# A change to a kernel

A Trainium2 kernel in Tile. Each change is traced through the code before it is run; then its result is given, and at the end why.

## The inputs

From the reference program:

~~~python
D_MODEL = 1024
BATCH = 1
SEQ = 1024
DEPTH = 1
DEC_BATCH = 8
DEC_SEQ = 8
PAST_LEN = 8192
PAGE_SIZE = 128
BRANCH_W = D_MODEL // 2
N_BRANCH = 3
N_POOL_GROUPS = 4
POOL_WINDOWS = (2, 4, 8, 16)
POOL_GROUP_W = BRANCH_W // N_POOL_GROUPS
POOL_BUF = max(POOL_WINDOWS) - 1
CONV_WIDTH = 31
CONV_BUF = CONV_WIDTH - 1
N_MEM = 256
N_XHEADS = 4
XHEAD_DIM = BRANCH_W // N_XHEADS
N_IN_SLICES = 7
IN_COLS = N_IN_SLICES * BRANCH_W + N_BRANCH * D_MODEL
EPS = 1e-6
kernel_name = "hybrid_pool_conv_memattn_decoder_step"
_drawn_inputs = setup_inputs
def setup_inputs(seed: int = 0) -> dict:
    key = jax.random.key(seed)
    ks = jax.random.split(key, 24)
    f = jnp.float32
    W = BRANCH_W
    nrm = lambda k, shape, s: jax.random.normal(k, shape, f) * s
    return {
        "x_prompt": nrm(ks[0], (BATCH, SEQ, D_MODEL), 1.0),
        "x_sample": nrm(ks[1], (DEC_BATCH, DEC_SEQ, D_MODEL), 1.0),
        "state_pool": nrm(ks[2], (DEPTH, DEC_BATCH, POOL_BUF, W), 1.0),
        "state_conv": nrm(ks[3], (DEPTH, DEC_BATCH, CONV_BUF, W), 0.5),
        "cache_mem_k": nrm(ks[4], (DEPTH, DEC_BATCH, N_MEM, N_XHEADS, XHEAD_DIM), 1.0),
        "cache_mem_v": nrm(ks[5], (DEPTH, DEC_BATCH, N_MEM, N_XHEADS, XHEAD_DIM), 1.0),
        "mem_prompt": nrm(ks[6], (BATCH, N_MEM, D_MODEL), 1.0),
        "norm_pre": 1.0 + nrm(ks[7], (DEPTH, D_MODEL), 0.05),
        "norm_post": 1.0 + nrm(ks[8], (DEPTH, D_MODEL), 0.05),
        "mem_norm": 1.0 + nrm(ks[9], (DEPTH, D_MODEL), 0.05),
        "w_mem_kv": nrm(ks[10], (DEPTH, D_MODEL, 2 * W), D_MODEL ** -0.5),
        "w_in": nrm(ks[11], (DEPTH, D_MODEL, IN_COLS), D_MODEL ** -0.5),
        "pool_w": nrm(ks[12], (DEPTH, N_POOL_GROUPS, POOL_GROUP_W, POOL_GROUP_W), POOL_GROUP_W ** -0.5),
        "pool_scale": 1.0 + nrm(ks[13], (DEPTH, W), 0.1),
        "conv_w": nrm(ks[14], (DEPTH, CONV_WIDTH, W), CONV_WIDTH ** -0.5),
        "conv_b": nrm(ks[15], (DEPTH, W), 0.02),
        "conv_ln_g": 1.0 + nrm(ks[16], (DEPTH, W), 0.05),
        "conv_ln_b": nrm(ks[17], (DEPTH, W), 0.02),
        "w_branch": nrm(ks[18], (DEPTH, N_BRANCH, W, D_MODEL), W ** -0.5),
        "w_out": nrm(ks[19], (DEPTH, D_MODEL, D_MODEL), D_MODEL ** -0.5),
    }
def setup_inputs(seed=0):
    import zlib
    import numpy as np
    out = dict(_drawn_inputs(seed))
    spreads = {}
    factors = {'conv_b': 3.39, 'conv_ln_b': 7.128}
    for name, (base, spread) in spreads.items():
        noise = np.random.default_rng([zlib.crc32(name.encode()), seed]).standard_normal(out[name].shape)
        drawn = base * np.exp(spread * noise) if base else spread * noise
        out[name] = __import__('jax').numpy.asarray(drawn.astype(out[name].dtype))
    for name, factor in factors.items():
        out[name] = (out[name] * factor).astype(out[name].dtype)
    return out
~~~

## The kernel

This version passes the check below.

~~~python
import concourse.bass as bass
import concourse.tile as tile
from concourse import mybir
from concourse.masks import make_identity
from concourse._compat import with_exitstack
F32 = mybir.dt.float32
F16 = mybir.dt.float16
AF = mybir.ActivationFunctionType
ALU = mybir.AluOpType
AX = mybir.AxisListType
P = 128
D = 1024
KT = D // P
S = 1024
DB = 8
DS = 8
NS = DB * DS
T = S + NS
W = 512
WT = W // P
NMEM = 256
H = 4
HD = 128
WINS = (2, 4, 8, 16)
PB = 15
CW = 31
CB = CW - 1
EPS = 1e-6
TOK = [(0, 364), (364, 364), (728, 360)]
HALF = S // 2
NQ = 20
LN_AT = 39
LDPR = (9, 3)
NWS = 7
RATES = [(1.1, 2.2), (1, 1.4), (0.9, 1), (1, 1.2), (2.3, 1.4), (1.1, 1.8), (0.8, 0.9), (1.3, 0.2), (0.8, 1)]
CONV_PINNED = 1
WAIT = "wait"
WS = 16.0
GATE0 = 7 * W
@with_exitstack
def hybrid_layer_kernel(ctx, tc, i, o):
    nc = tc.nc
    cst = ctx.enter_context(tc.tile_pool(name="cst", bufs=1))
    sb = ctx.enter_context(tc.tile_pool(name="sb", bufs=1))
    psp = ctx.enter_context(tc.tile_pool(name="psp", bufs=4, space=bass.MemoryType.PSUM))
    cnt = [0]
    def nm(p):
        cnt[0] += 1
        return f"{p}{cnt[0]}"
    def pm():
        return psp.tile([P, 512], F32, tag="pm", bufs=4, name=nm("pm"))
    def pb():
        return psp.tile([P, 512], F32, tag="pb", bufs=4, name=nm("pb"))
    def Q(shape, dt=F32):
        return sb.tile(shape, dt, tag="Q", bufs=NQ, name=nm("q"))
    def half(shape=(P, HALF), dt=F32):
        return sb.tile(list(shape), dt, tag="half", bufs=5, name=nm("h"))
    def tiny(shape, dt=F32):
        return sb.tile(shape, dt, tag="tiny", bufs=24, name=nm("t"))
    def hilo(src, hi, lo, scale=1.0, eng=None):
        nc.scalar.activation(hi, src, AF.Copy, scale=scale)
        if isinstance(scale, float) and scale == 1.0:
            (eng or nc.vector).tensor_tensor(lo, src, hi, ALU.subtract)
        else:
            nc.vector.scalar_tensor_tensor(lo, src, scale, hi, ALU.mult, ALU.subtract)
    def mm3(out, wx, start=True, stop=True, partial=False, pinned=False):
        n = len(wx)
        for j, (wh, wl, xh, xl) in enumerate(wx):
            ins = nc.tensor.matmul(out, wh, xh, start=start and j == 0, stop=False, skip_group_check=partial)
            if pinned and j == 0:
                tc.keep_in_program_order(ins)
            nc.tensor.matmul(out, wh, xl, start=False, stop=False, skip_group_check=partial)
            nc.tensor.matmul(out, wl, xh, start=False, stop=stop and j == n - 1, skip_group_check=partial)
    jobs, rest = [], []
    conv_q = []
    def job_step():
        for queue in (jobs, rest):
            for _ in range(len(queue)):
                if not queue:
                    break
                g = queue.pop(0)
                try:
                    said = next(g)
                except StopIteration:
                    continue
                queue.insert(1, g)
                if said is not WAIT:
                    return
    def drain_jobs():
        while jobs or rest:
            job_step()
    ready = {}
    def until(what, bi):
        def f():
            while ready.get((what, bi), 0) < WT:
                job_step()
        return f
    def now(what, bi, n=1):
        ready[what, bi] = ready.get((what, bi), 0) + n
    def conv_step(n):
        for _ in range(min(n, len(conv_q))):
            conv_q.pop(0)()
    ident = cst.tile([P, P], F32, name="ident")
    make_identity(nc, ident)
    ones = cst.tile([P, P], F32, name="ones")
    nc.gpsimd.memset(ones, 1.0)
    meanw = cst.tile([P, P], F32, name="meanw")
    nc.gpsimd.memset(meanw, 1.0 / W)
    eps = cst.tile([P, 1], F32, name="eps")
    nc.gpsimd.memset(eps, EPS)
    nc.scalar.activation(tiny([P, 1]), eps, AF.Sqrt)
    def newton(s, v, shape, sc=1.0):
        p, n = shape
        r = tiny([P, n])[:p]
        nc.vector.reciprocal(r, s)
        t = tiny([P, n])[:p]
        if n == 1:
            nc.vector.scalar_tensor_tensor(t, r, v, r, ALU.mult, ALU.mult)
        else:
            nc.vector.tensor_tensor(t, r, r, ALU.mult)
            nc.vector.tensor_tensor(t, t, v, ALU.mult)
        nc.vector.tensor_scalar(t, t, -0.5, 1.5, ALU.mult, ALU.add)
        nc.vector.scalar_tensor_tensor(r, r, sc, t, ALU.mult, ALU.mult)
        return r
    def rstd_of(ss, inv_n, sc=1.0):
        p, n = ss.shape
        s = tiny([P, n])[:p]
        nc.scalar.activation(s, ss, AF.Sqrt, scale=inv_n, bias=eps[:p])
        v = tiny([P, n])[:p]
        nc.vector.tensor_scalar(v, ss, inv_n, EPS, ALU.mult, ALU.add)
        return newton(s, v, (p, n), sc)
    def load(src, rows, eng=None):
        x = Q([P, D])
        (eng or nc.sync).dma_start(out=x[:rows], in_=src)
        return x[:rows]
    def rstds(xs):
        ss = tiny([P, len(xs)])[: xs[0].shape[0]]
        for t, x in enumerate(xs):
            nc.scalar.activation(junk[: x.shape[0]], x, AF.Square, accum_out=ss[:, t : t + 1])
        return rstd_of(ss, 1.0 / D)
    BO = cst.tile([P, 7, 2, 4, HALF], F16, name="BO")
    junk = BO[:, 6].rearrange("p a k n -> p (a k n)")[:, : 2 * D].bitcast(F32)
    xt = [load(i["x_prompt"][0, t * P : (t + 1) * P, :], P) for t in range(2)]
    gpr = half((8, P))
    nc.sync.dma_start(out=gpr, in_=i["norm_pre"].rearrange("a (r c) -> (a r) c", c=P))
    xt += [load(i["x_prompt"][0, t * P : (t + 1) * P, :], P) for t in range(2, 4)]
    raw0 = {}
    def new_ws():
        return sb.tile([P, 2, 4, P], F16, tag="ws", bufs=NWS, name=nm("ws"))
    def new_raw():
        return sb.tile([P, 4, 2 * P], F32, tag="raw", bufs=4, name=nm("raw"))
    def load_pair(kh, c0):
        raw = new_raw()
        src = i["w_in"][0, kh * HALF : (kh + 1) * HALF, c0 : c0 + 2 * P]
        nc.sync.dma_start(out=raw, in_=src.rearrange("(k p) c -> p k c", p=P))
        return raw
    FIRST = 3 * W
    xt += [load(i["x_prompt"][0, t * P : (t + 1) * P, :], P) for t in range(4, 8)]
    raw0 = [load_pair(kh, FIRST) for kh in range(2)]
    xt += [load(i["x_prompt"][0, t * P : (t + 1) * P, :], P) for t in range(8, 8)]
    xs = load(i["x_sample"].rearrange("b s d -> (b s) d"), NS)
    mems = [load(i["mem_prompt"][0, t * P : (t + 1) * P, :], P) for t in range(2)]
    par = half((P, P))
    rows = [("mem_norm", 8), ("pool_scale", 4), ("conv_b", 4), ("conv_ln_g", 4), ("conv_ln_b", 4)]
    r0 = 0
    for name, n in rows:
        nc.sync.dma_start(out=par[r0 : r0 + n, :], in_=i[name].rearrange("a (r c) -> (a r) c", c=P))
        r0 += n
    cwr = half((CW * WT, P))
    nc.sync.dma_start(out=cwr, in_=i["conv_w"].rearrange("a j (r c) -> (a j r) c", c=P))
    B11, B21, B22, T1, T2, T3, T4 = range(7)
    BS = cst.tile([P, 2, KT, NS], F16, name="BS")
    g_pre = cst.tile([P, KT], F32, name="g_pre")
    def scale_x(xs, r, act):
        for t, x in enumerate(xs):
            if act:
                nc.scalar.activation(x, x, AF.Copy, scale=r[:, t : t + 1])
            else:
                nc.vector.tensor_scalar(x, x, r[:, t : t + 1], None, ALU.mult)
    def flip(k, t, bank=pb):
        p = bank()
        for c, x in enumerate(xt[4 * t : 4 * t + 4]):
            nc.tensor.transpose(p[:, c * P : (c + 1) * P], x[:, k * P : (k + 1) * P], ident)
        return p, g_pre[:, k : k + 1]
    def bo(n, k):
        return BO[:, n, 0, k, :], BO[:, n, 1, k, :]
    sg0, mem = {}, {}
    def startup():
        p = pb()
        nc.tensor.transpose(p[:, :KT], gpr, ident[:KT, :KT])
        nc.vector.tensor_copy(g_pre, p[:, :KT])
        w0 = [new_ws() for _ in range(4)]
        hx = [Q([P, 2, HALF]) for _ in range(4)]
        def first_w(j):
            hilo(raw0[j // 2][:, :, (j % 2) * P : (j % 2 + 1) * P], w0[j][:, 0], w0[j][:, 1], WS)
        r = rstds(xt[0:4])
        ps = [flip(k, 0, pb if k < 4 else pm) for k in range(KT - 1)]
        dg = half()
        for t in range(4):
            nc.vector.tensor_scalar(dg[:, t * P : (t + 1) * P], ident, r[:, t : t + 1], None, ALU.mult)
        p = pm()
        for t in range(4):
            nc.tensor.matmul(p[:, t * P : (t + 1) * P], ones, dg[:, t * P : (t + 1) * P], start=True, stop=True)
        rb = half()
        nc.scalar.activation(rb, p, AF.Copy)
        ps.append(flip(KT - 1, 0))
        first_w(0)
        rs_ = []
        for k in range(KT):
            p, gk = ps[k]
            f = hx[k % 4][:, k // 4, :]
            nc.vector.scalar_tensor_tensor(f, p, gk, rb, ALU.mult, ALU.mult)
            hilo(f, *bo(B11 if k < 4 else B21, k % 4), eng=nc.gpsimd if k % 2 else None)
            if k == 2:
                first_w(2)
            if k in (3, 7):
                rs_.append(rstds(xt[k + 1 - k // 4 * 2 : k + 3 - k // 4 * 2]))
        xs_r = rstds([xs])
        mem["r"] = rstds(mems)
        sg0.update({r: Q([P, T]) for r in range(2)})
        def first(r, t0, ops):
            p = pm()
            for kh in range(2):
                w, n = w0[2 * kh + r], ops[kh]
                mm3(p, [(w[:, 0, k, :], w[:, 1, k, :], n(k)[0], n(k)[1]) for k in range(4)], kh == 0, kh == 1)
            nc.scalar.activation(sg0[r][:, t0 : t0 + HALF], p, AF.Sigmoid, scale=1.0 / WS)
        first(0, 0, [lambda k: bo(B11, k), lambda k: bo(B21, k)])
        scale_x(xt[4:6], rs_[0], True)
        scale_x(xt[6:8], rs_[1], False)
        first_w(1)
        first_w(3)
        b12 = [Q([P, 2, 2, HALF], F16) for _ in range(2)]
        tq = [Q([P, 2, HALF]) for _ in range(4)]
        def second_half(k):
            p, gk = flip(k, 1)
            nc.vector.scalar_tensor_tensor(tq[k][:, 0], p, gk, hx[k][:, 0], ALU.mult, ALU.subtract)
            hilo(p, b12[k // 2][:, 0, k % 2], b12[k // 2][:, 1, k % 2], gk)
            p, gk = flip(k + 4, 1)
            nc.vector.scalar_tensor_tensor(tq[k][:, 1], p, gk, tq[k][:, 0], ALU.mult, ALU.subtract)
            hilo(p, *bo(B22, k), gk)
            hilo(tq[k][:, 0], *bo(T1, k), eng=nc.gpsimd)
        second_half(0)
        yield
        first(1, 0, [lambda k: bo(B11, k), lambda k: bo(B21, k)])
        yield
        for k in range(1, 4):
            second_half(k)
            yield
        for k in range(4):
            hilo(tq[k][:, 1], *bo(T2, k))
        for r in range(2):
            first(r, HALF, [lambda k: (b12[k // 2][:, 0, k % 2], b12[k // 2][:, 1, k % 2]), lambda k: bo(B22, k)])
            for k in (2 * r, 2 * r + 1):
                t3, t4 = half(), half()
                nc.gpsimd.tensor_tensor(t3, tq[k][:, 1], hx[k][:, 0], ALU.subtract)
                nc.gpsimd.tensor_tensor(t4, hx[k][:, 1], tq[k][:, 1], ALU.subtract)
                hilo(t3, *bo(T3, k))
                hilo(t4, *bo(T4, k), eng=nc.gpsimd)
            if r:
                break
            nc.vector.tensor_scalar(xs, xs, xs_r, None, ALU.mult)
            p = pb()
            for k in range(KT):
                nc.tensor.transpose(p[:, k * NS : (k + 1) * NS], xs[:, k * P : (k + 1) * P], ident[:NS, :NS])
            hs_ = half()
            nc.vector.tensor_tensor(
                hs_.rearrange("p (k n) -> p k n", k=KT), p.rearrange("p (k n) -> p k n", k=KT),
                g_pre.unsqueeze(2).to_broadcast([P, KT, NS]), ALU.mult)
            hilo(hs_, BS[:, 0].rearrange("p k n -> p (k n)"), BS[:, 1].rearrange("p k n -> p (k n)"))
        p = pm()
        for r in range(2):
            for kh in range(2):
                w = w0[2 * kh + r]
                mm3(p[:, r * NS : (r + 1) * NS], [(w[:, 0, k, :], w[:, 1, k, :], BS[:, 0, 4 * kh + k, :], BS[:, 1, 4 * kh + k, :]) for k in range(4)], kh == 0, kh == 1)
            nc.scalar.activation(sg0[r][:, S:], p[:, r * NS : (r + 1) * NS], AF.Sigmoid, scale=1.0 / WS)
    def mem_kv():
        memT = [Q([P, 2, KT // 2, NMEM], F16) for _ in range(2)]
        for t, m in enumerate(mems):
            nc.vector.tensor_scalar(m, m, mem["r"][:, t : t + 1], None, ALU.mult)
        def wload(hf, kp):
            raw = Q([P, 2, W])
            src = i["w_mem_kv"][0, kp * 2 * P : (kp + 1) * 2 * P, hf * W : (hf + 1) * W]
            nc.sync.dma_start(out=raw, in_=src.rearrange("(k p) c -> p k c", p=P))
            return raw
        yield
        for k in range(0, KT, 2):
            p = pb()
            for kk in range(2):
                for t, m in enumerate(mems):
                    c = kk * 256 + t * P
                    nc.tensor.transpose(p[:, c : c + P], m[:, (k + kk) * P : (k + kk + 1) * P], ident)
            for kk in range(2):
                gk = g_mem[:, k + kk : k + kk + 1]
                hilo(p[:, kk * 256 : (kk + 1) * 256], *(memT[k // 4][:, part, (k + kk) % 4, :] for part in range(2)), scale=gk)
            if k % 4:
                yield
        mem["kT"] = kT = Q([P, 2, H, NMEM], F16)
        for hf in range(2):
            pkv = [pb(), pb()]
            nxt = wload(hf, 0)
            for kp in range(4):
                raw = nxt
                if kp < 3:
                    nxt = wload(hf, kp + 1)
                w = Q([P, 2, 2, W], F16)
                hilo(raw, w[:, 0], w[:, 1], WS)
                yield
                for kk in range(2):
                    k = 2 * kp + kk
                    for m in range(2):
                        sl = slice(m * P, (m + 1) * P)
                        mh, ml = (memT[k // 4][:, part, k % 4, sl] for part in range(2))
                        mm3(pkv[m], [(mh, ml, w[:, 0, kk], w[:, 1, kk])], start=k == 0, stop=k == KT - 1)
            kv = Q([P, 2, W])
            for m in range(2):
                nc.scalar.activation(kv[:, m, :], pkv[m], AF.Copy, scale=1.0 / WS)
            nc.sync.dma_start(out=o["mem_v" if hf else "mem_k"][0, 0].rearrange("(m p) h d -> p m (h d)", p=P), in_=kv)
            yield
            if hf:
                mem["vS"] = vS = Q([P, 2, 2, W], F16)
                hilo(kv, vS[:, 0], vS[:, 1], eng=nc.gpsimd)
                continue
            for h in range(0, H, 2):
                p = pb()
                for a in range(2):
                    for m in range(2):
                        c = (a * 2 + m) * P
                        nc.tensor.transpose(p[:, c : c + P], kv[:, m, (h + a) * HD : (h + a + 1) * HD], ident)
                hilo(p, *(kT[:, part, h : h + 2, :].rearrange("p h m -> p (h m)") for part in range(2)))
            mem["k"] = True
            yield
        mem["v"] = True
        yield
    us = cst.tile([P, WT, DB, CB + DS], F32, name="us")
    es = cst.tile([P, WT, DB, PB + DS], F32, name="es")
    corr = cst.tile([P, WT, 16], F32, name="corr")
    pws = cst.tile([P, 2, WT, P], F16, name="pws")
    def states():
        stc = Q([120, 2, W])
        nc.sync.dma_start(
            out=stc, in_=i["state_conv"][0].rearrange("b r c -> (b r) c").rearrange("(a p) c -> p a c", p=120))
        stp = Q([120, W])
        nc.sync.dma_start(out=stp, in_=i["state_pool"][0].rearrange("b r c -> (b r) c"))
        pwr = Q([P, WT, P])
        nc.sync.dma_start(out=pwr, in_=i["pool_w"][0].rearrange("g c d -> c g d"))
        yield
        for ch in range(WT):
            p = pb()
            for a in range(2):
                nc.tensor.transpose(p[:, a * 120 : (a + 1) * 120], stc[:, a, ch * P : (ch + 1) * P], ident[:120, :120])
            nc.scalar.activation(us[:, ch, :, :CB], p[:, :240].rearrange("p (b j) -> p b j", b=DB), AF.Copy)
            if ch % 2:
                yield
        p = pb()
        for g in range(WT):
            nc.tensor.transpose(p[:, g * 120 : (g + 1) * 120], stp[:, g * P : (g + 1) * P], ident[:120, :120])
        nc.scalar.activation(es[:, :, :, :PB], p[:, :480].rearrange("p (g b j) -> p g b j", g=WT, b=DB), AF.Copy)
        nc.gpsimd.memset(corr, 1.0)
        for g, win in enumerate(WINS):
            for j in range(win - 1):
                nc.gpsimd.memset(corr[:, g, j : j + 1], float(win) / (j + 1))
        hilo(pwr, pws[:, 0], pws[:, 1], WS)
        yield
        nc.sync.dma_start(out=o["conv_s"][0][:, : CB - DS, :], in_=i["state_conv"][0][:, DS:, :])
        nc.sync.dma_start(out=o["pool_s"][0][:, : PB - DS, :], in_=i["state_pool"][0][:, DS:, :])
        yield
    stages = []
    rate = [1, 1]
    def mm_op(out, w, n, start, stop, pinned=False):
        mm3(out, [(w[:, 0, k, :], w[:, 1, k, :], BO[:, n, 0, k, :], BO[:, n, 1, k, :]) for k in range(4)], start, stop, True, pinned)
    def mm_smp(out, w, kh, start, stop):
        mm3(out, [(w[:, 0, k, :], w[:, 1, k, :], BS[:, 0, 4 * kh + k, :], BS[:, 1, 4 * kh + k, :]) for k in range(4)], start, stop)
    early = {}
    def pair(c0, dest, block, smp, sc=1.0 / WS, src=None, late=False):
        v = {}
        def ldw(kh):
            def f():
                v["raw", kh] = load_pair(kh, c0)
            return f
        def A(r, kh):
            return src(r, kh) if src else v["raw", kh][:, :, r * P : (r + 1) * P]
        def sop(name, a, b, op):
            out = sb.tile([P, 4, P], F32, tag="sr", bufs=3, name=nm("sr"))
            v[name] = [out[:, k] for k in range(4)] if src else out
            for x, y, z in zip(v[name], a, b) if src else [(out, a, b)]:
                nc.gpsimd.tensor_tensor(x, y, z, op)
        def spl(name, what):
            w = v["w", name] = new_ws()
            if src:
                for k, x in enumerate(what()):
                    hilo(x, w[:, 0, k], w[:, 1, k], 1.0)
            else:
                hilo(what(), w[:, 0], w[:, 1], WS)
        def post(dst, ps, base):
            nc.vector.scalar_tensor_tensor(dst, ps, sc, base, ALU.mult, ALU.add)
        def prep_a11():
            spl("a11", lambda: A(0, 0))
        def prep0():
            if not ahead:
                prep_a11()
            sop("s1", A(1, 0), A(1, 1), ALU.add)
            sop("s2", v["s1"], A(0, 0), ALU.subtract)
        def prep1():
            spl("s1", lambda: v["s1"])
            sop("s4", A(0, 1), v["s2"], ALU.subtract)
        def prep2():
            spl("s2", lambda: v["s2"])
            sop("s3", A(0, 0), A(1, 0), ALU.subtract)
        def prep3():
            spl("a12", lambda: A(0, 1))
        def prep4():
            spl("s3", lambda: v["s3"])
        def prep5():
            spl("a22", lambda: A(1, 1))
            if smp:
                spl("a21", lambda: A(1, 0))
        def prep6():
            spl("s4", lambda: v["s4"])
        def kept(name, ps):
            v[name] = half()
            nc.scalar.activation(v[name], ps, AF.Copy, scale=sc)
        def m0():
            v["b"] = pm()
            mm_op(v["b"], v["w", "a11"], B11, True, False)
        def e0():
            kept("p1", v["b"])
        def m1():
            v["d"] = pm()
            mm_op(v["d"], v["w", "s1"], T1, True, False)
        def m2():
            mm_op(v["b"], v["w", "s2"], T2, False, False)
        def e2():
            kept("u2", v["b"])
        def m3():
            v["a"] = pm()
            mm_op(v["a"], v["w", "a12"], B21, True, True, bool(src) and not late)
        def e3():
            c = dest(0, 0)
            post(c, v["a"], v["p1"])
            block(0, 0, c, None)
        def m4():
            mm_op(v["b"], v["w", "s3"], T3, False, False)
        def e4():
            kept("u3", v["b"])
            c = dest(1, HALF)
            post(c, v["d"], v["u3"])
            block(1, HALF, c, None)
        def m5():
            if smp:
                v["s"] = pm()
                mm_smp(v["s"][:, :NS], v["w", "a11"], 0, True, False)
                mm_smp(v["s"][:, :NS], v["w", "a12"], 1, False, True)
                mm_smp(v["s"][:, NS : 2 * NS], v["w", "a22"], 1, True, False)
                mm_smp(v["s"][:, NS : 2 * NS], v["w", "a21"], 0, False, True)
            mm_op(v["b"], v["w", "a22"], T4, False, True)
        def e5():
            for r in range(2) if smp else ():
                smp(r, v["s"][:, r * NS : (r + 1) * NS])
            block(1, 0, v["b"], sc)
        def m6():
            mm_op(v["d"], v["w", "s4"], B22, False, True)
        def e6():
            c = dest(0, HALF)
            post(c, v["d"], v["u2"])
            block(0, HALF, c, None)
        ahead = not stages
        preps = [prep0, prep1, prep2, prep3, prep4, prep5, prep6]
        mms = [m0, m1, m2, m3, m4, m5, m6]
        evs = [e0, None, e2, e3, e4, e5, e6]
        loads = [] if src else [ldw(0), ldw(1)]
        if late:
            preps = [None, *preps[:5], lambda: (prep5(), prep6())]
        if ahead:
            early.update(
                load=[*loads], first=lambda: (prep_a11(), m0(), e0()),
                second=lambda: (prep3(), m3()))
            loads, preps[3], mms[0], evs[0], mms[3] = [], None, None, None, None
        for j in range(7):
            stages.append([loads if j == 0 else [], preps[j], mms[j], evs[j], [], *rate])
    def after(f):
        stages[-1][4].append(f)
    U, Y = [None] * WT, [None] * WT
    def logistic(dst, src, scale, near_exp):
        if near_exp:
            nc.scalar.activation(dst, src, AF.Tanh, scale=0.5 * scale)
            nc.vector.tensor_scalar(dst, dst, 0.5, 0.5, ALU.mult, ALU.add)
        else:
            nc.scalar.activation(dst, src, AF.Sigmoid, scale=scale)
    def sig_pair(c0, tiles, near_exp=False):
        def tile_of(r):
            if r not in tiles:
                tiles[r] = Q([P, T])
            return tiles[r]
        def dest(r, t0):
            return tile_of(r)[:, t0 : t0 + HALF]
        def block(r, t0, ap, scale):
            logistic(dest(r, t0), ap, scale or 1.0, near_exp)
        def smp(r, ap):
            logistic(tile_of(r)[:, S:], ap, 1.0 / WS, near_exp)
        pair(c0, dest, block, smp)
    def val_pair(ch0, sg):
        def dest(r, t0):
            ch = ch0 + r
            if U[ch] is None:
                U[ch] = Q([P, CB + S])
                nc.gpsimd.memset(U[ch][:, :CB], 0.0)
            return U[ch][:, CB + t0 : CB + t0 + HALF]
        def block(r, t0, ap, scale):
            g = sg[r][:, t0 : t0 + HALF]
            if scale:
                nc.vector.scalar_tensor_tensor(dest(r, t0), ap, scale, g, ALU.mult, ALU.mult)
            else:
                nc.gpsimd.tensor_tensor(ap, ap, g, ALU.mult)
        def smp(r, ap):
            v = lambda z: z.rearrange("p (b s) -> p b s", b=DB)
            nc.vector.scalar_tensor_tensor(us[:, ch0 + r, :, CB:], v(ap), 1.0 / WS, v(sg[r][:, S:]), ALU.mult, ALU.mult)
        pair(2 * W + ch0 * P, dest, block, smp)
    def conv_tap(ch, j):
        def f():
            if j == 0:
                Y[ch] = Q([P, T])
            wj = cw[:, ch, j : j + 1]
            acc, src = Y[ch][:, :S], U[ch][:, j : j + S]
            if j == 0:
                ins = nc.vector.tensor_scalar(acc, src, wj, c_b[:, ch : ch + 1], ALU.mult, ALU.add)
            else:
                ins = nc.vector.scalar_tensor_tensor(acc, src, wj, acc, ALU.mult, ALU.add)
            if CONV_PINNED:
                tc.keep_in_program_order(ins)
        return f
    def conv_samples(ch):
        for b0 in range(0, DB, 4):
            src = us[:, ch, b0 : b0 + 4, :DS]
            src = bass.AP(src.tensor, src.offset, [*src.ap, (1, CW)])
            pr = Q([P, 4, DS, CW])
            nc.gpsimd.tensor_tensor(pr, src, cw[:, ch, :].unsqueeze(1).unsqueeze(1).to_broadcast([P, 4, DS, CW]), ALU.mult)
            yield
            r = tiny2([P, NS])[:, : 4 * DS]
            nc.vector.tensor_reduce(r, pr.rearrange("p b s j -> p (b s) j"), AX.X, ALU.add)
            nc.vector.tensor_scalar(Y[ch][:, S + b0 * DS : S + (b0 + 4) * DS], r, c_b[:, ch : ch + 1], None, ALU.add)
    def tails(name, ch0, prompt, smp, n):
        tl = half((P, 2, 2 * P))
        p = pb()
        cps = []
        for r in range(2):
            c = tiny2([P, NS])
            nc.gpsimd.tensor_copy(c.rearrange("p (b s) -> p b s", b=DB), smp(ch0 + r))
            cps.append(c)
        yield
        for r in range(2):
            nc.tensor.transpose(p[:n, r * P : (r + 1) * P], prompt(ch0 + r), ident)
            nc.tensor.transpose(p[:NS, 256 + r * P : 256 + (r + 1) * P], cps[r], ident)
        nc.scalar.activation(tl[:n, 0, :], p[:n, :256], AF.Copy)
        nc.scalar.activation(tl[:NS, 1, :], p[:NS, 256:], AF.Copy)
        cs = slice(ch0 * P, (ch0 + 2) * P)
        nc.sync.dma_start(out=o[name + "_p"][0, 0, :, cs], in_=tl[:n, 0, :])
        nc.sync.dma_start(out=o[name + "_s"][0][:, n - DS :, cs], in_=tl[:NS, 1, :])
        yield
    def tiny2(shape, dt=F32):
        return sb.tile(shape, dt, tag="tiny2", bufs=2, name=nm("v"))
    def conv_pair(ch0):
        if ch0:
            sg = {}
            sig_pair(3 * W + ch0 * P, sg, True)
        else:
            sg = sg0
        val_pair(ch0, sg)
        def then():
            rest.append(tails("conv", ch0, lambda ch: U[ch][:, S:], lambda ch: us[:, ch, :, CB:], CB))
            for ch in (ch0, ch0 + 1):
                conv_q.extend(conv_tap(ch, j) for j in range(CW))
                conv_q.append(lambda ch=ch: rest.append(conv_samples(ch)))
        after(then)
    def silu_pair(c0, tiles, near_exp=False):
        x = {}
        def tile_of(r):
            if r not in tiles:
                tiles[r] = Q([P, T])
            return tiles[r]
        def dest(r, t0):
            x[r, t0] = half()
            return x[r, t0]
        def block(r, t0, ap, scale):
            d = tile_of(r)[:, t0 : t0 + HALF]
            logistic(d, ap, scale or 1.0, near_exp)
            if scale:
                nc.vector.scalar_tensor_tensor(d, ap, scale, d, ALU.mult, ALU.mult)
            else:
                nc.gpsimd.tensor_tensor(d, ap, d, ALU.mult)
        def smp(r, ap):
            d = tile_of(r)[:, S:]
            logistic(d, ap, 1.0 / WS, near_exp)
            nc.vector.scalar_tensor_tensor(d, ap, 1.0 / WS, d, ALU.mult, ALU.mult)
        pair(c0, dest, block, smp)
    X = [[None] * WT for _ in range(3)]
    qsc = HD**-0.5
    def q_pair(h0, q):
        def dest(r, t0):
            return half()
        def put(r, t0, n, ap, scale):
            if r not in q:
                q[r] = Q([P, 2, T], F16)
            hilo(ap, q[r][:, 0, t0 : t0 + n], q[r][:, 1, t0 : t0 + n], scale or 1.0, nc.gpsimd)
        def block(r, t0, ap, scale):
            put(r, t0, HALF, ap, scale)
        def smp(r, ap):
            put(r, S, NS, ap, qsc / WS)
        pair(5 * W + h0 * P, dest, block, smp, qsc / WS)
    def softmax_rows(pst, n, pr):
        nm_ = tiny([P, n])
        nc.vector.tensor_reduce(nm_, pst, AX.X, ALU.max, negate=True)
        sm = tiny([P, n])
        for a in range(n):
            nc.scalar.activation(pr[:, a, :], pst[:, a, :], AF.Exp, bias=nm_[:, a : a + 1], accum_out=sm[:, a : a + 1])
        rr = tiny([P, n])
        nc.vector.reciprocal(rr, sm)
        for a in range(n):
            nc.vector.tensor_scalar(pr[:, a, :], pr[:, a, :], rr[:, a : a + 1], None, ALU.mult)
    def head(h, q, sx):
        hs = slice(h * HD, (h + 1) * HD)
        for tg in range(2):
            while "k" not in mem:
                yield WAIT
            kT = mem["kT"]
            prs = Q([P, 4, NMEM])
            for tp in range(2):
                p = pb().rearrange("p (a m) -> p a m", a=2)
                for a in range(2):
                    tk = (tg * 4 + tp * 2 + a) * P
                    mm3(p[:, a, :], [(q[:, 0, tk : tk + P], q[:, 1, tk : tk + P], kT[:, 0, h, :], kT[:, 1, h, :])])
                softmax_rows(p, 2, prs[:, tp * 2 : tp * 2 + 2, :])
            yield
            pT = Q([P, 2, 2, HALF], F16)
            for c in range(2):
                p = pb()
                for tt in range(4):
                    nc.tensor.transpose(p[:, tt * P : (tt + 1) * P], prs[:, tt, c * P : (c + 1) * P], ident)
                hilo(p, pT[:, 0, c, :], pT[:, 1, c, :])
            yield
            while "done" not in sx or "v" not in mem:
                yield WAIT
            vS = mem["vS"]
            p = pb()
            mm3(p, [(vS[:, 0, c, hs], vS[:, 1, c, hs], pT[:, 0, c, :], pT[:, 1, c, :]) for c in range(2)])
            if X[2][h] is None:
                X[2][h] = Q([P, 2, T], F16)
            ts = slice(tg * HALF, (tg + 1) * HALF)
            xg = sx[h % 2][:, ts]
            nc.vector.tensor_tensor(xg, p, xg, ALU.mult)
            hilo(xg, X[2][h][:, 0, ts], X[2][h][:, 1, ts], eng=nc.gpsimd)
            if tg:
                now("prompt", 2)
            yield
    qb = {}
    sxs = cst.tile([P, H, NS], F32, name="sxs")
    def attn_pair(h0):
        sx, q = {}, {}
        q_pair(h0, q)
        def then():
            if not qb:
                qb[0] = Q([P, 2, DB, H, H * DS], F16)
                nc.gpsimd.memset(qb[0], 0.0)
            for r in range(2):
                h = h0 + r
                for part in range(2):
                    nc.gpsimd.tensor_copy(
                        qb[0][:, part, :, h, h * DS : (h + 1) * DS], q[r][:, part, S:].rearrange("p (b s) -> p b s", b=DB))
                jobs.append(head(h, q[r], sx))
        after(then)
        silu_pair(6 * W + h0 * P, sx, True)
        def gates():
            sx["done"] = True
            for r in range(2):
                nc.gpsimd.tensor_copy(sxs[:, h0 + r, :], sx[r][:, S:])
        after(gates)
    def sample_attention():
        oS = pb()
        q = qb[0]
        def kload(b):
            kr = Q([P, 2, W])
            nc.sync.dma_start(out=kr, in_=i["cache_mem_k"][0, b].rearrange("(m p) h d -> p m (h d)", p=P))
            return kr
        def vload(b):
            vr = Q([P, 2, W])
            nc.sync.dma_start(out=vr, in_=i["cache_mem_v"][0, b].rearrange("(m p) h d -> p m (h d)", p=P))
            return vr
        kr = kload(0)
        for bg in range(2):
            sc = pb()
            for b4 in range(4):
                b = bg * 4 + b4
                nxt = kload(b + 1) if b4 < 3 else vload(bg * 4)
                kb = Q([P, 2, H, NMEM], F16)
                for hp in range(0, H, 2):
                    p = pb()
                    for a in range(2):
                        for m in range(2):
                            c = (a * 2 + m) * P
                            nc.tensor.transpose(p[:, c : c + P], kr[:, m, (hp + a) * HD : (hp + a + 1) * HD], ident)
                    hilo(p, *(kb[:, part, hp : hp + 2, :].rearrange("p h m -> p (h m)") for part in range(2)))
                kr = nxt
                yield
                mm3(sc[b4 * 32 : (b4 + 1) * 32, :NMEM], [(q[:, 0, b, h, :], q[:, 1, b, h, :], kb[:, 0, h, :], kb[:, 1, h, :]) for h in range(H)])
            vr = kr
            pr = half((P, 1, NMEM))
            softmax_rows(sc[:, :NMEM].rearrange("p (a m) -> p a m", a=1), 1, pr)
            yield
            p = pb()
            for c in range(2):
                nc.tensor.transpose(p[:, c * P : (c + 1) * P], pr[:, 0, c * P : (c + 1) * P], ident)
            pT = half((P, 2, 2, P), F16)
            hilo(p[:, :256], *(pT[:, part].rearrange("p c t -> p (c t)") for part in range(2)))
            for b4 in range(4):
                b = bg * 4 + b4
                nxt = vload(b + 1) if b4 < 3 else (kload(bg * 4 + 4) if bg == 0 else None)
                vb = Q([P, 2, 2, W], F16)
                hilo(vr, vb[:, 0], vb[:, 1], eng=nc.gpsimd)
                vr = nxt
                yield
                for h in range(H):
                    hs = slice(h * HD, (h + 1) * HD)
                    cs = slice(b4 * 32 + h * DS, b4 * 32 + (h + 1) * DS)
                    c0 = h * NS + b * DS
                    mm3(oS[:, c0 : c0 + DS], [(vb[:, 0, c, hs], vb[:, 1, c, hs], pT[:, 0, c, cs], pT[:, 1, c, cs]) for c in range(2)])
            kr = vr
        nc.vector.tensor_tensor(sxs, oS[:, : H * NS].rearrange("p (h t) -> p h t", h=H), sxs, ALU.mult)
        for h in range(H):
            hilo(sxs[:, h, :], X[2][h][:, 0, S:], X[2][h][:, 1, S:])
        now("samples", 2, WT)
        yield
    E = [None] * WT
    def pin_pair(g0):
        def dest(r, t0):
            g = g0 + r
            if E[g] is None:
                E[g] = Q([P, PB + S])
                nc.gpsimd.memset(E[g][:, :PB], 0.0)
            return E[g][:, PB + t0 : PB + t0 + HALF]
        def block(r, t0, ap, scale):
            if scale:
                nc.scalar.activation(dest(r, t0), ap, AF.Copy, scale=scale)
        def smp(r, ap):
            nc.scalar.activation(es[:, g0 + r, :, PB:], ap.rearrange("p (b s) -> p b s", b=DB), AF.Copy, scale=1.0 / WS)
        pair(g0 * P, dest, block, smp)
    def pool_groups(g0, sp):
        for r in range(2):
            g = g0 + r
            win = WINS[g]
            cur, cus, wid = E[g], es[:, g].rearrange("p b j -> p (b j)"), 1
            ne, ns = PB + S, DB * (PB + DS)
            while wid < win:
                nx, nxs = Q([P, ne]), sb.tile([P, ns], F32, tag="esn", bufs=2, name=nm("esn"))
                f = 2 * wid - 1
                nc.gpsimd.tensor_tensor(nx[:, f:], cur[:, f:], cur[:, wid - 1 : wid - 1 + ne - f], ALU.add)
                nc.gpsimd.tensor_tensor(nxs[:, f:], cus[:, f:], cus[:, wid - 1 : wid - 1 + ns - f], ALU.add)
                cur, cus, wid = nx, nxs, 2 * wid
                yield
            wp = cur[:, PB:]
            nc.vector.tensor_tensor(wp[:, : win - 1], wp[:, : win - 1], corr[:, g, : win - 1], ALU.mult)
            nc.vector.scalar_tensor_tensor(wp, wp, 1.0 / win, E[g][:, PB:], ALU.mult, ALU.subtract)
            mixd = Q([P, 2, T], F16)
            hilo(wp, mixd[:, 0, :S], mixd[:, 1, :S])
            cus = cus.rearrange("p (b j) -> p b j", b=DB)[:, :, PB:]
            nc.vector.scalar_tensor_tensor(cus, cus, 1.0 / win, es[:, g, :, PB:], ALU.mult, ALU.subtract)
            hilo(cus, *(mixd[:, part, S:].rearrange("p (b s) -> p b s", b=DB) for part in range(2)))
            yield
            while "done" not in sp:
                yield WAIT
            X[0][g] = Q([P, 2, T], F16)
            for t0, n in TOK:
                p = pb()
                ts = slice(t0, t0 + n)
                mm3(p[:, :n], [(pws[:, 0, g, :], pws[:, 1, g, :], mixd[:, 0, ts], mixd[:, 1, ts])])
                a = sp[r][:, ts]
                nc.vector.scalar_tensor_tensor(a, p[:, :n], psc[:, g : g + 1], a, ALU.mult, ALU.mult)
            hilo(sp[r], X[0][g][:, 0], X[0][g][:, 1])
            now("prompt", 0)
            now("samples", 0)
            yield
    def pool_pair(g0):
        sp = {}
        pin_pair(g0)
        def then():
            rest.append(tails("pool", g0, lambda g: E[g][:, S:], lambda g: es[:, g, :, PB:], PB))
            jobs.append(pool_groups(g0, sp))
        after(then)
        silu_pair(W + g0 * P, sp)
        after(lambda: sp.update(done=True))
    done = {}
    def layer_norm():
        blocks = [(0, HALF), (HALF, HALF), (S, NS)]
        ntt = S // P + 1
        var = cst.tile([P, ntt], F32, name="var")
        nc.vector.memset(var, 1.0)
        def chan_add(srcs, n):
            a, b = half(), half()
            nc.gpsimd.tensor_tensor(a[:, :n], srcs[0], srcs[1], ALU.add)
            nc.gpsimd.tensor_tensor(b[:, :n], srcs[2], srcs[3], ALU.add)
            nc.gpsimd.tensor_tensor(a[:, :n], a[:, :n], b[:, :n], ALU.add)
            return a
        for t0, n in blocks:
            ys = [Y[ch][:, t0 : t0 + n] for ch in range(WT)]
            a = chan_add(ys, n)
            yield
            yield
            p = pb()
            nc.tensor.matmul(p[:, :n], meanw, a[:, :n], start=True, stop=True)
            for y in ys:
                nc.vector.tensor_tensor(y, y, p[:, :n], ALU.subtract)
            yield
            acc = half()
            for ch, y in enumerate(ys):
                sq = acc if ch == 0 else half()
                nc.scalar.activation(sq[:, :n], y, AF.Square)
                if ch:
                    nc.gpsimd.tensor_tensor(acc[:, :n], acc[:, :n], sq[:, :n], ALU.add)
            yield
            yield
            p = pb()
            for c in range(0, n, P):
                m = min(P, n - c)
                tt = (t0 + c) // P
                nc.tensor.matmul(p[:m, tt : tt + 1], acc[:, c : c + m], ones[:, :1], start=True, stop=True)
            m, tt, nt = min(P, n), t0 // P, (n + P - 1) // P
            nc.vector.tensor_scalar(var[:m, tt : tt + nt], p[:m, tt : tt + nt], 1.0 / W, EPS, ALU.mult, ALU.add)
            yield
        sd = tiny([P, ntt])
        nc.scalar.activation(sd, var, AF.Sqrt)
        rs = newton(sd, var, (P, ntt))
        yield
        yield
        for t0, n in blocks:
            p = pb()
            for c in range(0, n, P):
                m = min(P, n - c)
                tt = (t0 + c) // P
                dg = half()
                nc.vector.tensor_scalar(dg[:m, :m], ident[:m, :m], rs[:m, tt : tt + 1], None, ALU.mult)
                nc.tensor.matmul(p[:, c : c + m], ones[:m, :], dg[:m, :m], start=True, stop=True)
            for ch in range(WT):
                y = Y[ch][:, t0 : t0 + n]
                nc.vector.tensor_tensor(y, y, p[:, :n], ALU.mult)
            yield
        for ch in range(WT):
            y = Y[ch]
            for t0, n in blocks:
                yb = y[:, t0 : t0 + n]
                sg = half()
                nc.scalar.activation(sg[:, :n], yb, AF.Sigmoid, scale=ln_g[:, ch : ch + 1], bias=ln_b[:, ch : ch + 1])
                nc.vector.tensor_scalar(yb, yb, ln_g[:, ch : ch + 1], ln_b[:, ch : ch + 1], ALU.mult, ALU.add)
                nc.gpsimd.tensor_tensor(yb, yb, sg[:, :n], ALU.mult)
            yield
        done["ln"] = True
        yield
    def cgate_pair(ch0):
        cg = {}
        silu_pair(4 * W + ch0 * P, cg)
        def gated():
            for r in range(2):
                ch = ch0 + r
                while "ln" not in done:
                    yield WAIT
                nc.gpsimd.tensor_tensor(cg[r], cg[r], Y[ch], ALU.mult)
                yield
                yield
                X[1][ch] = Q([P, 2, T], F16)
                hilo(cg[r], X[1][ch][:, 0], X[1][ch][:, 1])
                now("prompt", 1)
                now("samples", 1)
                yield
        after(lambda: jobs.append(gated()))
    M = [None] * KT
    def merge(bi, first, last):
        for dp in range(KT // 2):
            sg = {}
            sig_pair(GATE0 + bi * D + dp * 2 * P, sg)
            if dp == 0:
                after(until("prompt", bi))
            v = {}
            def ld(dp=dp, v=v):
                v["raw"] = new_raw()
                src = i["w_branch"][0, bi, :, dp * 2 * P : (dp + 1) * 2 * P]
                nc.sync.dma_start(out=v["raw"], in_=src.rearrange("(k p) c -> p k c", p=P))
            def prep(r, v=v):
                w = v[r] = new_ws()
                hilo(v["raw"][:, :, r * P : (r + 1) * P], w[:, 0], w[:, 1], WS)
            order = [(r, tn) for r in range(2) for tn in range(3)]
            if dp in (0, KT // 2 - 1):
                order = [(0, 0), (0, 1), (1, 0), (1, 1), (0, 2), (1, 2)]
            for nth, (r, tn) in enumerate(order):
                t0, n = TOK[tn]
                def mm(r=r, t0=t0, n=n, v=v, tn=tn):
                    p = v["p", r, tn] = pb()
                    w = v[r]
                    ts = slice(t0, t0 + n)
                    mm3(p[:, :n], [(w[:, 0, k, :], w[:, 1, k, :], X[bi][k][:, 0, ts], X[bi][k][:, 1, ts]) for k in range(WT)])
                def ev(r=r, t0=t0, n=n, v=v, tn=tn, d=dp * 2 + r, sg=sg):
                    p, g = v["p", r, tn][:, :n], sg[r][:, t0 : t0 + n]
                    nc.vector.scalar_tensor_tensor(g, p, 1.0 / WS, g, ALU.mult, ALU.mult)
                    if last and d >= KT - 2:
                        nc.vector.tensor_tensor(M[d][:, t0 : t0 + n], M[d][:, t0 : t0 + n], g, ALU.add)
                    elif tn == 2 and first:
                        M[d] = sg[r]
                    elif tn == 2:
                        nc.gpsimd.tensor_tensor(M[d], M[d], sg[r], ALU.add)
                pr = (lambda r=r, prep=prep: prep(r)) if tn == 0 else None
                stages.append([[ld] if nth == 0 else [], pr, mm, ev, [], *rate])
                if dp == 0 and nth == 3:
                    after(until("samples", bi))
    sections = [
        lambda: conv_pair(0),
        lambda: attn_pair(0),
        lambda: attn_pair(2),
        lambda: (after(lambda: jobs.append(sample_attention())), conv_pair(2)),
        lambda: merge(2, True, False),
        lambda: (pool_pair(0), pool_pair(2)),
        lambda: merge(0, False, False),
        lambda: (after_ln(), cgate_pair(0), cgate_pair(2)),
        lambda: merge(1, False, True),
    ]
    def ln_start():
        conv_step(len(conv_q))
        drain_jobs()
        jobs.append(layer_norm())
    def after_ln():
        stages[-LN_AT][4].append(ln_start)
    for section, r in zip(sections, RATES):
        rate[:] = r
        section()
    last_pair = len(stages) - 13
    WO = [None] * KT
    gp = {}
    def wo_load(k):
        def f():
            WO[k] = Q([P, D]) if k < 4 else new_raw().rearrange("p a b -> p (a b)")
            nc.sync.dma_start(out=WO[k], in_=i["w_out"][0, k * P : (k + 1) * P, :])
        return f
    def wo_split(n, kh, ch):
        for k in range(4):
            hilo(WO[4 * kh + k][:, ch * HALF : (ch + 1) * HALF], *bo(n, k), WS)
    def wo_less(kh, ch, a, b):
        for k in range(4):
            x, y, z = (WO[4 * q + k][:, c * HALF : (c + 1) * HALF] for q, c in ((kh, ch), a, b))
            nc.gpsimd.tensor_tensor(x, y, z, ALU.subtract)
    for k in range(KT):
        stages[last_pair + (-3 + k if k < 4 else k - 4)][4].append(wo_load(k))
    for s, f in [
        (0, lambda: (wo_split(B11, 0, 0), wo_less(0, 1, (0, 1), (0, 0)))),
        (2, lambda: wo_split(T1, 0, 1)),
        (5, lambda: wo_split(B21, 1, 0)),
        (6, lambda: (wo_split(B22, 1, 1), wo_less(1, 1, (1, 1), (0, 1)))),
        (7, lambda: wo_split(T2, 1, 1)),
        (8, lambda: wo_less(0, 0, (1, 1), (0, 0))),
        (9, lambda: (wo_split(T3, 0, 0), wo_less(1, 0, (1, 0), (1, 1)))),
        (10, lambda: wo_split(T4, 1, 0)),
    ]:
        stages[last_pair + s][4].append(f)
    def x_of(tt):
        m = min(P, T - tt * P)
        x = Q([P, D])[:m]
        src = i["x_prompt"][0, tt * P : tt * P + m, :] if tt < S // P else i["x_sample"].rearrange("b s d -> (b s) d")
        nc.sync.dma_start(out=x, in_=src)
        return x
    xo = {}
    def load_x(*tts):
        def f():
            if not gp:
                gp[0] = Q([P, D])
                nc.sync.dma_start(out=gp[0], in_=i["norm_post"][0:1, :].to_broadcast([P, D]))
            for tt in tts:
                xo[tt] = x_of(tt)
        return f
    class Rows:
        def __init__(self, tt):
            self.tt, self.m, self.halves = tt, min(P, T - tt * P), 0
            self.y, self.ss = Q([P, D])[: self.m], tiny([P, 2])[: self.m]
        def part(self, hf_, ap, sc):
            m, cs = self.m, slice(hf_ * W, (hf_ + 1) * W)
            nc.scalar.activation(half()[:m], ap, AF.Square, scale=sc, accum_out=self.ss[:, hf_ : hf_ + 1])
            self.halves += 1
            if self.halves == 2:
                st = tiny([P, 1])[:m]
                nc.vector.tensor_tensor(st, self.ss[:, 0:1], self.ss[:, 1:2], ALU.add)
            nc.vector.scalar_tensor_tensor(self.y[:, cs], ap, sc, gp[0][:m, cs], ALU.mult, ALU.mult)
            if self.halves < 2:
                return
            rr, tt = rstd_of(st, 1.0 / D), self.tt
            dst = o["y_p"][0, tt * P : tt * P + m, :] if tt < S // P else o["y_s"].rearrange("b s d -> (b s) d")
            for hf_ in range(2):
                cs = slice(hf_ * W, (hf_ + 1) * W)
                nc.vector.scalar_tensor_tensor(self.y[:, cs], self.y[:, cs], rr, xo[tt][:, cs], ALU.mult, ALU.add)
                nc.sync.dma_start(out=dst[:, cs], in_=self.y[:, cs])
    def out_pair(t):
        rows = {}
        def of(r):
            if r not in rows:
                rows[r] = Rows(t + 4 * r)
            return rows[r]
        def dest(r, c0):
            return of(r).y[:, c0 : c0 + HALF]
        def block(r, c0, ap, scale):
            of(r).part(c0 // HALF, ap, scale or 1.0)
        pair(None, dest, block, None, src=lambda r, kh: [
            M[4 * kh + k][:, (t + 4 * r) * P : (t + 4 * r + 1) * P] for k in range(4)], late=t == 0)
    smp_out = {}
    def samples_split():
        w = smp_out["x"] = new_ws().rearrange("p a k n -> p (a k n)").rearrange("p (a k n) -> p a k n", a=2, k=KT)
        for k in range(KT):
            hilo(M[k][:, S:], w[:, 0, k], w[:, 1, k])
    def samples_products():
        w = smp_out["x"]
        p = smp_out["p"] = pb()
        for d in range(KT):
            cs = slice(d % 4 * P, (d % 4 + 1) * P)
            ops = [(B11, 0), (B21, 1)] if d < 4 else [(B11, 0), (T1, 0), (B22, 1)]
            mm3(p[:, d * NS : (d + 1) * NS], [
                (BO[:, n, 0, k, cs], BO[:, n, 1, k, cs], w[:, 0, 4 * kh + k], w[:, 1, 4 * kh + k])
                for n, kh in ops for k in range(4)])
    def samples_out():
        ys = smp_out["y"] = half()
        nc.scalar.activation(ys, smp_out["p"], AF.Copy, scale=1.0 / WS)
    def samples_turn():
        rows = Rows(8)
        for hf_ in range(2):
            p = pb()
            for d in range(WT):
                c = (hf_ * WT + d) * NS
                nc.tensor.transpose(p[:NS, d * P : (d + 1) * P], smp_out["y"][:, c : c + NS], ident)
            rows.part(hf_, p[:NS], 1.0)
    rate[:] = 0, 0
    out_pair(0)
    stages.append([[], samples_split, samples_products, samples_out, [], 0, 0])
    out_pair(1)
    after(samples_turn)
    out_pair(2)
    out_pair(3)
    at = len(stages) - 29
    for s, tts in ((-1, (0, 4)), (5, (8,)), (7, (1, 5)), (14, (2, 6)), (21, (3, 7))):
        stages[at + s][4].append(load_x(*tts))
    start = startup()
    for f in early["load"]:
        f()
    next(start)
    next(start)
    early["first"]()
    next(start)
    early["second"]()
    for _ in start:
        pass
    pps = pb()
    nc.tensor.transpose(pps[:, :r0], par[:r0, :], ident[:r0, :r0])
    nc.tensor.transpose(pps[:, 128 : 128 + CW * WT], cwr, ident[: CW * WT, : CW * WT])
    parT = cst.tile([P, r0], F32, name="parT")
    nc.vector.tensor_copy(parT, pps[:, :r0])
    g_mem = parT[:, 0:8]
    p_sc, c_b, ln_g, ln_b = (parT[:, 8 + 4 * j : 12 + 4 * j] for j in range(4))
    psc = cst.tile([P, WT], F32, name="psc")
    nc.vector.tensor_scalar(psc, p_sc, 1.0 / WS, None, ALU.mult)
    cw = cst.tile([P, WT, CW], F32, name="cw")
    nc.vector.tensor_copy(cw.rearrange("p r j -> p j r"), pps[:, 128 : 128 + CW * WT].rearrange("p (j r) -> p j r", r=WT))
    jobs.append(states())
    jobs.append(mem_kv())
    LD, PR = LDPR
    n = len(stages)
    due = [0, 0]
    for s in range(-LD, n):
        if s + LD < n:
            for f in stages[s + LD][0]:
                f()
        if 0 <= s + PR < n and stages[s + PR][1]:
            stages[s + PR][1]()
        if s < 0:
            continue
        if stages[s][2]:
            stages[s][2]()
        due[0] += stages[s][5]
        due[1] += stages[s][6]
        conv_step(int(due[0]))
        due[0] %= 1
        if stages[s][3]:
            stages[s][3]()
        for f in stages[s][4]:
            f()
        for _ in range(int(due[1])):
            job_step()
        due[1] %= 1
    drain_jobs()
_INS = ["x_prompt", "x_sample", "state_pool", "state_conv", "cache_mem_k", "cache_mem_v", "mem_prompt", "norm_pre",
        "norm_post", "mem_norm", "w_mem_kv", "w_in", "pool_w", "pool_scale", "conv_w", "conv_b", "conv_ln_g",
        "conv_ln_b", "w_branch", "w_out"]
_OUTS = [("y_p", (1, S, D)), ("y_s", (DB, DS, D)), ("pool_p", (1, 1, PB, W)), ("conv_p", (1, 1, CB, W)),
         ("mem_k", (1, 1, NMEM, H, HD)), ("mem_v", (1, 1, NMEM, H, HD)), ("pool_s", (1, DB, PB, W)),
         ("conv_s", (1, DB, CB, W))]
def kernel(**inputs):
    import numpy as np
    import concourse.bacc as bacc
    from concourse.bass_utils import run_bass_kernel_spmd
    nc = bacc.Bacc("TRN2", target_bir_lowering=False, num_devices=1)
    arrays, ins, outs = {}, {}, {}
    for name in _INS:
        a = np.ascontiguousarray(inputs[name])
        arrays[f"in_{name}"] = a
        ins[name] = nc.dram_tensor(f"in_{name}", a.shape, mybir.dt.from_np(a.dtype), kind="ExternalInput").ap()
    for name, shape in _OUTS:
        outs[name] = nc.dram_tensor(f"out_{name}", shape, F32, kind="ExternalOutput").ap()
    with tile.TileContext(nc, schedule_with_timeline_sim=True) as tc:
        hybrid_layer_kernel(tc, ins, outs)
    r = run_bass_kernel_spmd(nc, [arrays], core_ids=[0])
    return tuple(r.results[0][f"out_{name}"] for name, _ in _OUTS)
~~~

## The check

Each version is built for the chip and then run in the instruction-level simulator with its race detector on. The run must end, and the outputs must be finite and agree with the reference within bounds. A version can fail by a data race, a semaphore race, a deadlock, NaN or inf, wrong values, a read of memory that it has not written, or a refusal by the build. The simulator fills memory that was never written with NaN and refuses most reads of bytes that still belong to an earlier tile. Tile gives a tile its slot at its first write; tiles of one tag take their slots in the order in which the code first writes them, while other ready work may be reordered; a deadlock over slots is found when the kernel is built. The race detector takes semaphore waits and drains, with what follows from them, as order. Queue order serves between TensorE's matmuls and transposes, except in the row-tile case below; on another engine it does not order a compute instruction's write after an earlier compute instruction's read, whatever the distance. It also counts as data races, when nothing orders them, two engines on one PSUM bank and 32-partition quadrant, reads included; two matmuls from different row tiles of one tiling mode into one bank and quadrant; and two Pool instructions in which different Q7 cores both read or both write the same 16 partitions, the cores being counted from each operand's start partition. A wait on an engine's compute instruction covers its earlier compute instructions. Most reads of SBUF or PSUM bytes last written under another tensor's name are refused, padding included.

## Change 1, to the kernel above

~~~diff
--- before.py
+++ after.py
@@ -28,7 +28,7 @@
 EPS = 1e-6
 TOK = [(0, 364), (364, 364), (728, 360)]
 HALF = S // 2
-NQ = 20
+NQ = 24
 LN_AT = 39
 LDPR = (9, 3)
 NWS = 7
~~~

### Trace

1. The diff has one hunk: `NQ = 20` becomes `NQ = 24`. `NQ` is read only in `Q()`, as `sb.tile(shape, dt, tag="Q", bufs=NQ, ...)`. It touches the slot count of tag "Q" in SBUF pool `sb`. No shape, PSUM bank, index, loop or engine choice changes.

2. Size of one Q slot. The slot takes the largest tile of the tag.
 - `Q([P, D])`: 1024 x 4 = 4096 bytes per partition.
 - `Q([P, CB + S])`: 1054 x 4 = 4216.
 - `Q([P, PB + S])`: 1039 x 4 = 4156.
 - `Q([P, 4, DS, CW])`: 992 x 4 = 3968.
 - `Q([P, 2, DB, H, H * DS], F16)`: 2048 x 2 = 4096.
 - `Q([P, T])`: 1088 x 4 = 4352, and `Q([P, 2, T], F16)`: 2176 x 2 = 4352.
 The slot is 4352 bytes, already a multiple of 32. Twenty slots take 87040 bytes; twenty-four take 104448. Growth is 17408 bytes per partition.

3. Do more slots disturb ordering or liveness? A larger `bufs` lets a new tile take a free slot sooner and only removes waits on releases. Every tile keeps its own writers and readers. Tile generates the semaphores from accesses, and no line addresses a slot by number. A slot cycle that did not exist with 20 is not created by 24. The remaining question is whether the slots fit.

4. Other tags of `sb`, in bytes per partition:
 - "half": 5 x 2048 = 10240 (512 fp32; `half((P, 2, 2 * P))` is also 2048).
 - "tiny": the widest is `tiny([P, ntt])` with ntt = 9, 36 bytes padded to 64; 24 x 64 = 1536.
 - "tiny2": `[P, NS]`, 2 x 256 = 512.
 - "ws": 2 x 4 x 128 x 2 = 2048; 7 slots = 14336.
 - "raw": 4 x 256 x 4 = 4096; 4 slots = 16384.
 - "sr": 4 x 128 x 4 = 2048; 3 slots = 6144.
 - "esn": 184 x 4 = 736; 2 slots = 1472.
 Without Q this is 50624. With Q it is 137664 before and 155072 after.

5. Pool `cst`, `bufs=1`:
 - `ident`, `ones`, `meanw`: 3 x 512 = 1536; `eps`: 32 padded.
 - `BO`: 7 x 2 x 4 x 512 x 2 = 57344. `junk` is a view of it and costs nothing.
 - `BS`: 2 x 8 x 64 x 2 = 2048; `g_pre`: 32.
 - `us`: 4 x 8 x 38 x 4 = 4864; `es`: 4 x 8 x 23 x 4 = 2944.
 - `corr`: 256; `pws`: 2048; `sxs`: 1024.
 - `var`: 64 padded; `parT`: 24 x 4 = 96; `psc`: 32 padded; `cw`: 496 padded to 512.
 The sum is 72832.

6. Totals. Before: 137664 + 72832 = 210496. After: 155072 + 72832 = 227904. The Trainium skill's SBUF page gives 224 KiB active per partition on trn2, less 16 KiB of DMA-descriptor scratch, so about 208 KiB = 212992 bytes for tiles. The passing version leaves 2496 bytes, less than a single further Q slot of 4352. The changed version exceeds the room by 14912.

7. Could the room be the full 224 KiB = 229376? Then 227904 would fit with 1472 spare. The kernel gives no line that removes the scratch: `bacc.Bacc("TRN2", target_bir_lowering=False, num_devices=1)` passes no option on it, and the reservation is stated as a carveout of the 224. Padding is also not the cause of the excess: the unpadded values differ by well under 1 KiB, against 14912 bytes over.

8. Could pool lifetimes save space? Both pools are entered by `ctx.enter_context` at the top and stay open to the end of `hybrid_layer_kernel`, so `cst` and `sb` coexist. Tags inside a pool have separate slots. The only other pool, `psp`, is in PSUM: 4 "pm" plus 4 "pb" tiles of 2 KiB fill its 8 banks, unchanged. Nothing offsets the growth.

9. Weighing. Ordering, values and slot liveness give no fault. The space excess is certain for any schedule, since it comes from declared tags and shapes, and it is met at allocation before anything runs. The forecast is a refusal by the build for lack of SBUF space; the one reservation is whether the 16 KiB scratch is held back in this build.

Verdict before the run: the build refuses it (chance of passing: 5 in 100).

### Result

The version was refused by the build.

~~~text
ValueError: Not enough space for pool "sb" with 151.4375 kb per partition, max_allocated=0 in MemoryType.SB. There was 136.71875 kb per partition left
  Pool allocated at kernel.py:44
  line 1107, in kernel: hybrid_layer_kernel(tc, ins, outs)
~~~

## Why change 1 failed

Another version passed the same check. Against the failing version:

~~~diff
--- before.py
+++ after.py
@@ -1095,7 +1095,7 @@
     import numpy as np
     import concourse.bacc as bacc
     from concourse.bass_utils import run_bass_kernel_spmd
-    nc = bacc.Bacc("TRN2", target_bir_lowering=False, num_devices=1)
+    nc = bacc.Bacc("TRN2", target_bir_lowering=False, num_devices=1, dynamic_dma_scratch_size=1024)
     arrays, ins, outs = {}, {}, {}
     for name in _INS:
         a = np.ascontiguousarray(inputs[name])
~~~

The rule comes from the message: pool "sb" must fit in what is left per partition. `NQ = 24` with `bufs=NQ` makes 24 slots of the widest "Q" tile, `Q([P, T])` or `Q([P, 2, T], F16)`, 4352 bytes: 104448 bytes. The tags "half" (10240), "tiny" (1536), "tiny2" (512), "ws" (14336), "raw" (16384), "sr" (6144) and "esn" (1472) add 50624. The total is 155072 bytes, exactly the message's 151.4375 kb. It reports 136.71875 kb left, 140000 bytes, so the pool is 15072 bytes too large.

The Trainium skill's SBUF page gives 224 KiB active less 16 KiB of DMA-descriptor scratch, 212992 bytes. The printed `cst` tiles take 72832, which would leave 140160; the other 160 bytes have no printed source.

With `NQ = 20` the pool needs 137664 bytes and fits, with 2336 spare. The repair keeps `NQ = 24` and adds `dynamic_dma_scratch_size=1024`. If that replaces a 16384-byte scratch, 15360 bytes come free, 155360 are available, and 288 remain. That reading agrees with the pass, though the argument's default is not printed. It cures the shortage by giving real room and does not silence a check.

On a chip. The build refuses this version, so no program exists and nothing reaches a chip.

The trace in hindsight. The forecast was right. Steps 2, 4, 5 and 6 decided it; the 155072 bytes for `sb` match the message to the byte. Step 6 is false in two figures: "leaves 2496 bytes" should be 2336 (140000 - 137664), and "exceeds the room by 14912" should be 15072 (155072 - 140000). Step 7 repeats "14912 bytes over", again 15072, and its "1472 spare" should be 1312, for the same 160 bytes. The 160 bytes between them are held by something not printed.

The result settles the doubt left in steps 7 and 9: the scratch is held back in this build, since 140000 bytes were left and not 156384. Step 3's finding that ordering and slot liveness stay sound agrees with the pass of the other version, which keeps 24 slots.

To carry over. When a change raises `bufs` on a tag, multiply the added slots by the tag's widest tile and compare with the room left after what this pool already takes, the other pools and the 16 KiB DMA-descriptor scratch, checking whether the `Bacc` call changes that scratch.
